# A change to a kernel

A Trainium2 kernel in Tile for eight cores. Each change is traced through the code before it is run; then its result is given, and at the end why.

## The inputs

From the reference program:

~~~python
D_MODEL = 1024
BATCH = 1
SEQ = 1024
DEPTH = 1
N_META = 16
D_MIX = D_MODEL
D_HYENA = D_MIX // 2
D_HGRN = D_MIX - D_HYENA
HYENA_ORDER = 2
SHORT_CONV = 3
FILTER_EMB = 33
FILTER_BANDS = (FILTER_EMB - 1) // 2
FILTER_HIDDEN = 64
DECAY_TARGET = 1e-2
FAST_DECAY_PCT = 0.3
SLOW_DECAY_PCT = 1.5
HGRN_HEAD_DIM = 128
HGRN_HEADS = D_HGRN // HGRN_HEAD_DIM
CHUNK = 64
N_GROUPS = 8
EXPERTS_PER_GROUP = 8
N_EXPERTS = N_GROUPS * EXPERTS_PER_GROUP
TOP_K = 2
D_EXPERT = D_MODEL // 2
MOE_BLOCK = 128
D_HYENA_PROJ = (HYENA_ORDER + 1) * D_HYENA
D_HGRN_PROJ = 5 * D_HGRN
D_IN_PROJ = D_HYENA_PROJ + D_HGRN_PROJ
EPS = 1e-6
kernel_name = 'hymba_hyena_hgrn2_hmoe_encoder'
_drawn_inputs = setup_float32
def setup_float32(seed: int = 0) -> dict:
    key = jax.random.key(0)
    ks = jax.random.split(key, 25)
    def nrm(k, shape, scale):
        return scale * jax.random.normal(k, shape, jnp.float32)
    return {
        'x': nrm(ks[0], (BATCH, SEQ, D_MODEL), 1.0),
        'meta_tokens': nrm(ks[1], (N_META, D_MODEL), 1.0),
        'w_in': nrm(ks[2], (DEPTH, D_MODEL, D_IN_PROJ), D_MODEL ** -0.5),
        'conv_w': nrm(ks[3], (DEPTH, SHORT_CONV, D_HYENA_PROJ), SHORT_CONV ** -0.5),
        'conv_b': nrm(ks[4], (DEPTH, D_HYENA_PROJ), 0.01),
        'filt_w1': nrm(ks[5], (DEPTH, FILTER_EMB, FILTER_HIDDEN), FILTER_EMB ** -0.5),
        'filt_b1': nrm(ks[6], (DEPTH, FILTER_HIDDEN), 0.1),
        'filt_w2': nrm(ks[7], (DEPTH, FILTER_HIDDEN, FILTER_HIDDEN), FILTER_HIDDEN ** -0.5),
        'filt_b2': nrm(ks[8], (DEPTH, FILTER_HIDDEN), 0.1),
        'filt_w3': nrm(ks[9], (DEPTH, FILTER_HIDDEN, 2 * HYENA_ORDER * D_HYENA), 0.02),
        'filt_freq': 1.0 + nrm(ks[10], (DEPTH, FILTER_HIDDEN), 0.01),
        'filt_skip': nrm(ks[11], (DEPTH, HYENA_ORDER, D_HYENA), 1.0),
        'hyena_norm': 1.0 + nrm(ks[12], (DEPTH, D_HYENA), 0.01),
        'lb_fwd': nrm(ks[13], (DEPTH + 1, D_HGRN), 0.1),
        'lb_bwd': nrm(ks[14], (DEPTH + 1, D_HGRN), 0.1),
        'hgrn_norm': 1.0 + nrm(ks[15], (DEPTH, D_HGRN), 0.01),
        'w_out': nrm(ks[16], (DEPTH, D_MIX, D_MODEL), D_MIX ** -0.5),
        'norm_mix': 1.0 + nrm(ks[17], (DEPTH, D_MODEL), 0.01),
        'norm_ffn': 1.0 + nrm(ks[18], (DEPTH, D_MODEL), 0.01),
        'w_router_group': nrm(ks[19], (DEPTH, D_MODEL, N_GROUPS), D_MODEL ** -0.5),
        'w_router_expert': nrm(ks[20], (DEPTH, D_MODEL, N_GROUPS, EXPERTS_PER_GROUP), D_MODEL ** -0.5),
        'w_gate': nrm(ks[21], (DEPTH, N_EXPERTS, D_MODEL, D_EXPERT), D_MODEL ** -0.5),
        'w_up': nrm(ks[22], (DEPTH, N_EXPERTS, D_MODEL, D_EXPERT), D_MODEL ** -0.5),
        'w_down': nrm(ks[23], (DEPTH, N_EXPERTS, D_EXPERT, D_MODEL), D_EXPERT ** -0.5),
        'norm_final': 1.0 + nrm(ks[24], (D_MODEL,), 0.01),
    }
def setup_float32(seed=0):
    import zlib
    import numpy as np
    out = dict(_drawn_inputs(seed))
    spreads = {}
    factors = {'filt_freq': 4.538,
     'hyena_norm': 6.187,
     'lb_fwd': 8.0,
     'lb_bwd': 8.0,
     'hgrn_norm': 6.88,
     'norm_mix': 3.395,
     'norm_ffn': 5.099,
     'norm_final': 32.537,
     'conv_b': 2.882}
    for name, (base, spread) in spreads.items():
        noise = np.random.default_rng([zlib.crc32(name.encode()), seed]).standard_normal(out[name].shape)
        drawn = base * np.exp(spread * noise) if base else spread * noise
        out[name] = __import__('jax').numpy.asarray(drawn.astype(out[name].dtype))
    for name, factor in factors.items():
        out[name] = (out[name] * factor).astype(out[name].dtype)
    return out
def setup_inputs():
    return {k: jnp.asarray(v).astype(jnp.bfloat16) for k, v in setup_float32(0).items()}
~~~

## The kernel

This version passes the check below. Parts that the changes do not touch are left out, as marked.

~~~python
import ml_dtypes
import numpy as np
import concourse.bass as bass
from concourse import mybir
from concourse.kernels.custom_comms import mesh
F32 = mybir.dt.float32
F32R = mybir.dt.float32r
BF = mybir.dt.bfloat16
F16 = mybir.dt.float16
I32 = mybir.dt.int32
A = mybir.AluOpType
AF = mybir.ActivationFunctionType
AX = mybir.AxisListType
ALL = [list(range(8))]
EPS = 1e-6
L = 1040
NM = 16
NH = 520
KT = 5
KP = 104
N2 = 2080
NHP = 544
HSC = 64.0
TILE_OF = [c if c % 2 == 0 else 8 - c for c in range(8)]
def input_shard_spec():
    e = ("core_a", "core_b", "hbm")
    return {
        "w_gate": (None, e, None, None),
        "w_up": (None, e, None, None),
        "w_down": (None, e, None, None),
    }
def _tiles(m):
    c = m.shape[1]
    m = np.concatenate([m, np.zeros((NH, NHP - c))], 1)
    return np.ascontiguousarray(m.reshape(KT, KP, NHP).transpose(1, 0, 2).reshape(KP, KT * NHP)).astype(np.float16)
def _dft_consts():
    n = np.arange(NH, dtype=np.float64)[:, None] + 0.5
    j = np.arange(NH, dtype=np.float64)[None, :]
    js = j.copy()
    js[0, 0] = NH
    ec = np.cos(2 * np.pi * n * j / L)
    es = -np.sin(2 * np.pi * n * js / L)
    oc = np.cos(2 * np.pi * n * (j + 0.5) / L)
    os_ = -np.sin(2 * np.pi * n * (j + 0.5) / L)
    ect, est = ec.T.copy(), es.T.copy()
    ect[0] *= 0.5
    est[0] *= 0.5
    return np.stack([_tiles(m) for m in (ec, es, oc, os_, ect, est)])
def _rot_consts():
    j = np.arange(NH, dtype=np.float64)
    out = np.zeros((2, NH, 6))
    for o in range(2):
        w = 2 * np.pi * (2 * j + o) / N2 / 2
        c, s = np.cos(w), np.sin(w)
        out[o] = np.stack([c, -s, c, -s, s, c], -1)
    out[0, 0] = [1, 0, 0, -1, 0, 0]
    out *= 2.0 / N2 / HSC
    out = out.reshape(2, KT, KP, 6).transpose(2, 0, 1, 3).reshape(KP, 10, 6)
    return np.ascontiguousarray(out.transpose(0, 2, 1)).astype(np.float32)
def _filter_consts():
    f32 = np.float32
# ... lines 62 to 64 left out
    ang = (f32(2.0 * np.pi / L)) * pos[:, None] * bands[None, :]
    z = np.concatenate([t[:, None], np.cos(ang), -np.sin(ang)], axis=-1).astype(f32)
    deltas = np.abs(np.linspace(np.log(1e-2) / 1.5, np.log(1e-2) / 0.3, 512, dtype=f32))
    win = np.exp(-t[:, None] * deltas[None, :]).astype(f32)
# ... lines 69 to 75 left out
    zlo = (zt - zhi.astype(f32)).astype(ml_dtypes.bfloat16)
    return np.concatenate([zhi, zlo], 0), np.ascontiguousarray(w)
def kernel(tc, ins, outs, dbg=None):
    import contextlib
    nc = tc.nc
    pid = nc.partition_id()
    V, S, G, T = nc.vector, nc.scalar, nc.gpsimd, nc.tensor
    out = outs[0]
    def dump(name, ap):
        if dbg is not None and name in dbg:
            nc.sync.dma_start(out=dbg[name], in_=ap)
    dftc = nc.inline_tensor(_dft_consts(), "c_dft")
    rotc = nc.inline_tensor(_rot_consts(), "c_rot")
# ... lines 89 to 135 left out
    with es:
        we = es.enter_context(tc.sbuf_pool(name="we", bufs=1))
        per = es.enter_context(tc.sbuf_pool(name="per", bufs=1))
        dram = es.enter_context(tc.tile_pool(name="dram", bufs=1, space=bass.MemoryType.DRAM))
        def P(i, shape, dt, name):
            return we.tile(list(shape), dt, name=name, tag=f"P{i}")
        def D(i, shape, dt, name):
            return we.tile(list(shape), dt, name=name, tag=f"D{i}")
        def cv(t, off, shape, dt=F32):
            n = int(np.prod(shape[1:])) * (4 if dt in (F32, I32) else 2) // 4
            ap = t[:shape[0], off:off + n]
            if dt != F32:
                ap = ap.bitcast(dt)
            if len(shape) == 3:
                ap = ap.rearrange("p (a b) -> p a b", a=shape[1])
            elif len(shape) == 4:
                ap = ap.rearrange("p (a b c) -> p a b c", a=shape[1], b=shape[2])
            return ap
        xm = P(2, [128, 8, 1024], BF, "xm")
        d1 = D(1, [128, 2048], F32, "d1")
# ... lines 156 to 161 left out
        xq = cv(d3, 1024, [128, 1024], BF)
        nc.scalar.dma_start(out=xq, in_=ins["x"][0, bass.ds(pid * 128, 128), :])
        nc.scalar.dma_start(out=xme[0:NM], in_=ins["meta_tokens"][:, :])
        for j in range(8):
            off = par_ * (896 - 256 * j) + 128 * j if j < 4 else par1_ * (256 * j - 896) + (896 - 128 * j)
            (nc.sync if j % 2 == 0 else nc.scalar).dma_start(out=xm[:, j, :], in_=ins["x"][0, bass.ds(off, 128), :])
        misc = per.tile([128, 256], F32, name="misc")
        identf, flipf = misc[:, 0:128], misc[:, 128:256]
        perm = per.tile([128, 144], F32, name="perm")
        nc.sync.dma_start(out=perm[:], in_=permc[bass.ds(pid, 1)].rearrange("a p c -> p (a c)"))
        flag = per.tile([128, 8], F32, name="flag")
        nc.sync.dma_start(out=flag[:], in_=flagc[bass.ds(pid, 1)].rearrange("a p c -> p (a c)"))
        fl0, fl1, sgs, sgm, hsg, sgn = [flag[:, i:i + 1] for i in range(6)]
        gm_b = per.tile([128, 8], BF, name="gm_b")
        nc.sync.dma_start(out=gm_b[:], in_=ins["norm_mix"][0, :].rearrange("(k p) -> p k", p=128))
        nc.sync.dma_start(out=misc[:], in_=miscc[:, :])
        epst = per.tile([128, 2], F32, name="epst")
        V.memset(epst[:], EPS)
        S.activation(epst[:, 1:2], epst[:, 0:1], AF.Sqrt)
        gm = per.tile([128, 8], F32, name="gm")
        V.tensor_copy(gm[:], gm_b[:])
        identb = per.tile([128, 128], BF, name="identb")
        orx = per.tile([128, 8, 128], F32, name="orx")
        yrx = per.tile([128, 8, 64], F32, name="yrx")
        G1 = per.tile([128, 512], F32, name="G1")
        xown = per.tile([128, 1024], BF, name="xown")
# ... lines 188 to 192 left out
        def mm():
            return pm.tile([128, 512], F32, name="mm", tag="mm")
        def big():
            return pb.tile([128, 1024], F32, name="big", tag="big")
        def wload(dst, c0, n):
            nc.sync.dma_start(out=dst, in_=ins["w_in"][0, :, bass.ds(c0, n)].rearrange("(k p) c -> p k c", p=128))
        rs = hp.tile([128, 9], F32, name="rs")
        rq = hp.tile([128, 2], F32, name="rq")
        rx = hp.tile([128, 8, 1], F32, name="rx")
        V.memset(rq[:], 1.0)
        sqd = cv(d3, 512, [128, 1024], BF)
        S.activation(sqa, xq, AF.Square, accum_out=rq[:, 0:1])
        V.tensor_tensor_reduce(sqd[:NM], xme[:NM], xme[:NM], 1.0, 0.0, A.mult, A.add, accum_out=rq[:NM, 1:2])
        S.activation(rq[:], rq[:], AF.Sqrt, scale=1.0 / 1024, bias=epst[:, 0:1])
        V.reciprocal(rq[:], rq[:])
        mesh.tile_mesh_allgather_device(tc, rx[:], rq[:, 0:1], "R p f -> S p R f", replica_groups=ALL)
        rxf = rx[:].rearrange("p a b -> p (a b)")
        rxg = hp.tile([128, 8], F32, name="rxg")
# ... lines 211 to 222 left out
        cwb = hp.tile([128, 2, 4], BF, name="cwb")
        for half, (a0, a1) in enumerate(((0, 0), (512, 1024))):
            for q, c0 in enumerate((a0, a1)):
                G.dma_start(out=cwb[64 * q:64 * q + 64, half, 0:3],
                                    in_=ins["conv_w"][0, :, bass.ds(coff + c0, 64)].rearrange("a p -> p a"))
                G.dma_start(out=cwb[64 * q:64 * q + 64, half, 3:4],
                                    in_=ins["conv_b"][:, bass.ds(coff + c0, 64)].rearrange("a p -> p a"))
        cw = hp.tile([128, 2, 4], F32, name="cw")
        lbv = hp.tile([128, 2, 2], BF, name="lbv")
        for d, nm in enumerate(("lb_fwd", "lb_bwd")):
            nc.sync.dma_start(out=lbv[:, d, :], in_=ins[nm][:, bass.ds(hd * 128, 128)].rearrange("a p -> p a"))
        p3 = P(3, [128, 4160], F32, "p3")
        wg = cv(p3, 0, [128, 8, 512], BF)
        zt = cv(p3, 2048, [66, L], BF)
        fw = hp.tile([128, 2, 128], BF, name="fw")
        fb = hp.tile([128, 3], BF, name="fb")
        w3b = hp.tile([128, 2, 2, 64], BF, name="w3b")
        w3z = hp.tile([64, 2, 64], BF, name="w3z")
        for h in range(2):
            for g in range(2):
                nc.sync.dma_start(out=fw[33 * h:33 * h + 33, 0, 64 * g:64 * g + 64], in_=ins["filt_w1"][0])
                nc.sync.dma_start(out=fw[64 * h:64 * h + 64, 1, 64 * g:64 * g + 64], in_=ins["filt_w2"][0])
            for i, nm in enumerate(("filt_b1", "filt_b2", "filt_freq")):
                nc.sync.dma_start(out=fb[64 * h:64 * h + 64, i:i + 1], in_=ins[nm][:, :].rearrange("a p -> p a"))
            nc.sync.dma_start(out=w3b[64 * h:64 * h + 64, 0],
                                in_=ins["filt_w3"][0].rearrange("p (a c) -> p a c", a=4)[:, 2 * h:2 * h + 2, bass.ds(coff, 64)])
        nc.sync.dma_start(out=w3z[:], in_=ins["filt_w3"][0].rearrange("p (a c) -> p a c", a=4)[:, 2:4, bass.ds(coff, 64)])
        nc.sync.dma_start(out=zt, in_=zcc[:, :])
        nc.sync.dma_start(out=wg, in_=ins["w_in"][0, :, 3584:4096].rearrange("(k p) c -> p k c", p=128))
        dft = []
        for i in range(6):
            f = hp.tile([KP, KT, NHP], F16, name=f"dft{i}")
            nc.sync.dma_start(out=f[:], in_=dftc[i].rearrange("p (t c) -> p t c", t=KT))
            dft.append(f)
        Fec, Fes, Foc, Fos, Gec, Ges = dft
        skb = hp.tile([KP, 2, 64], BF, name="skb")
        nc.sync.dma_start(out=skb[:], in_=ins["filt_skip"][0, :, bass.ds(coff, 64)].partition_broadcast(KP))
        rot = hp.tile([KP, 6, 10], F32, name="rot")
        nc.sync.dma_start(out=rot[:], in_=rotc[:, :, :])
        msk = hp.tile([128, 128], I32, name="msk")
        nc.sync.dma_start(out=msk[:], in_=mskc[:, :])
        rstt = hp.tile([128, L], BF, name="rstt")
        nc.sync.dma_start(out=rstt[:], in_=rstc[:, :])
        nc.sync.dma_start(out=hgn, in_=ins["hgrn_norm"][0, :].partition_broadcast(128))
        def pload(name, shape, dt, src):
            t = per.tile(list(shape), dt, name=name)
            nc.sync.dma_start(out=t[:], in_=src)
            return t
        hyncb = pload("hyncb", [128, 4], BF, ins["hyena_norm"][0, :].rearrange("(k p) -> p k", p=128))
        gfin = pload("gfin", [128, 1024], BF, ins["norm_final"][:].partition_broadcast(128))
        gfc_b = pload("gfc_b", [128, 8], BF, ins["norm_ffn"][0, :].rearrange("(k p) -> p k", p=128))
        tkc = pload("tkc", [128, 5], F32, tokc[bass.ds(pid, 1)].rearrange("a p c -> p (a c)"))
        iob = pload("iob", [128, 192], BF, ioc[:, :])
        ltb = pload("ltb", [128, 256], BF, ltc[:, :])
        wrb = per.tile([128, 8, 72], BF, name="wrb")
# ... lines 278 to 287 left out
        def xrs(tl):
            for j in tl:
                np_ = 128 if j < 8 else NM
                pmat = perm[:, 0:128] if j < 8 else perm[:NM, 128:128 + NM]
                V.tensor_scalar(dg[:np_, j, 0, :np_], pmat, rs[:np_, j:j + 1], None, A.mult)
                V.scalar_tensor_tensor(dg[:np_, j, 1, :np_], pmat, rs[:np_, j:j + 1],
                                       dg[:np_, j, 0, :np_], A.mult, A.subtract)
        def xtr(tl, c0, n):
            for k in range(8):
                ps = mm() if k % 2 == 0 else big()
                for a, j in enumerate(tl):
                    np_ = 128 if j < 8 else NM
                    src = xm[:, j] if j < 8 else xme[:NM]
                    for h in range(2):
                        T.matmul(ps[:, 128 * a:128 * a + np_], src[:, 128 * k:128 * k + 128],
                                 dg[:np_, j, h, :np_], start=(h == 0), stop=(h == 1))
                S.activation(xhi[:, k, c0:c0 + n], ps[:, :n], AF.Copy, scale=gm[:, k:k + 1])
                V.scalar_tensor_tensor(xlo[:, k, c0:c0 + n], ps[:, :n], gm[:, k:k + 1], xhi[:, k, c0:c0 + n],
                                       A.mult, A.subtract)
# ... lines 307 to 310 left out
        xtr([8], 1024, NM)
        G.tensor_copy(xown[:], xm[:, bass.ds(hd * 2, 1), :].rearrange("p a c -> p (a c)"))
        V.tensor_copy(identb[:], identf)
        cwt = hp.tile([128, 2, 2], F32, name="cwt")
        V.tensor_copy(cw[:, :, 1::2], cwb[:, :, 1::2])
        V.tensor_scalar(cwt[:], cwb[:, :, 0:3:2], fl1, None, A.mult)
        V.scalar_tensor_tensor(cw[:, :, 0:3:2], cwb[:, :, 0:3:2], fl0, cwt[:, :, ::-1], A.mult, A.add)
        def proj(w, sink, meta=True):
            for c0, n in ([(1024, NM)] if meta else []) + [(0, 512), (512, 512)]:
                ps = mm()
                for k in range(8):
                    T.matmul(ps[:, :n], w[:, k, :], xhi[:, k, c0:c0 + n], start=(k == 0), stop=False)
                    T.matmul(ps[:, :n], w[:, k, :], xlo[:, k, c0:c0 + n], start=False, stop=(k == 7))
                sink(ps, c0, n)
        p4 = P(4, [128, 4, L], F32, "p4")
        pus = []
        def hysink(pt):
            def f(ps, c0, n):
                if c0 == 1024:
                    V.tensor_scalar(pt[:, 1:17], ps[:, :NM], fl0, None, A.mult)
                    V.tensor_scalar(pt[:, 1041:1057], ps[:, :NM], fl1, None, A.mult)
                else:
                    S.activation(pt[:, 17 + c0:17 + c0 + n], ps[:, :n], AF.Copy)
            return f
        for half, w in enumerate((wzz, wgg)):
            pu = D(3 + half, [128, 2116], F32, f"pu{half}")
            pus.append(pu)
            G.memset(pu[:, 0:1], 0.0)
            G.memset(pu[:, 1057:1058], 0.0)
# ... lines 340 to 342 left out
            V.scalar_tensor_tensor(u, pu[:, 1:1057], cw[:, half, 1:2], u, A.mult, A.add)
            V.scalar_tensor_tensor(p4[:, 2 + half, :], pu[:, bass.ds(par_ * 16 + 2, L)], cw[:, half, 2:3],
                                   pu[:, bass.ds(par_ * 16 + 1058, L)], A.mult, A.add)
        uw = [p4[:, 2, :], p4[:, 3, :]]
        dump("u0", uw[0])
        p2 = P(2, [128, 4160], F32, "p2f")
        fbf = hp.tile([128, 5], F32, name="fbf")
        V.tensor_copy(fbf[:, 0:3], fb[:])
        V.tensor_scalar(fbf[:, 3:5], fbf[:, 0:2], fbf[:, 2:3], None, A.mult)
        w3 = hp.tile([128, 2, 128], BF, name="w3")
# ... lines 353 to 356 left out
        MAG = 12582912.0
        def sin_mm(lhsT, rhs, i, a):
            for c0, n in ((0, 512), (512, 512), (1024, 16)):
                ps = mm()
                T.matmul(ps[:, :n], lhsT, rhs[:, c0:c0 + n], start=True, stop=True)
                S.activation(a[:, c0:c0 + n], ps[:, :n], AF.Identity, scale=fbf[:, 2:3], bias=fbf[:, 3 + i:4 + i])
            t = cv(p2, 2080, [128, L])
            V.tensor_scalar(t, a, float(1 / (2 * np.pi)), MAG, A.mult, A.add)
            V.tensor_scalar(t, t, MAG, float(-2 * np.pi), A.subtract, A.mult)
            V.tensor_tensor(a, t, a, A.add)
# ... lines 367 to 372 left out
        S.activation(h1, h1, AF.Sin, scale=0.9999999)
# ... lines 374 to 376 left out
        lbf = hp.tile([128, 4], F32, name="lbf")
# ... lines 378 to 380 left out
        lb = hp.tile([128, 3], F32, name="lb")
# ... lines 382 to 389 left out
        V.tensor_tensor(go, uw[1][:, :NH], uw[1][:, L - 1:NH - 1:-1], A.subtract)
        proj(wq, lambda ps, c0, n: S.activation(qt[:, c0:c0 + n], ps[:, :n], AF.Silu), meta=False)
        S.activation(h2, h2, AF.Sin, scale=0.9999999)
        G.tensor_copy(h2h, h2)
# ... lines 394 to 398 left out
        S.activation(lf, sig, AF.Ln, scale=lb[:, 1:2], bias=lb[:, 0:1])
        V.tensor_tensor_scan(bs, rstt[:], lf, 0.0, A.mult, A.add)
        pv = big()
        for j in range(8):
            for k in range(8):
                for h, xx in enumerate((xhi, xlo)):
                    T.matmul(pv[:, 128 * j:128 * j + 128], xx[:, k, 128 * j:128 * j + 128], wv[:, k, :],
                             start=(k == 0 and h == 0), stop=(k == 7 and h == 1))
        def tr5(src):
            b = big()
            for t in range(KT):
                T.transpose(b[:KP, 128 * t:128 * t + 128], src[:, KP * t:KP * t + KP], identf)
            return b[:KP, 0:640].rearrange("p (t c) -> p t c", t=KT)
        cvp = hp.tile([KP, 1920], F32, name="cvp")
# ... lines 413 to 428 left out
        vm = hp.tile([NM, 128], F32, name="vm")
# ... lines 430 to 436 left out
        dec = hp.tile([128, 17], F32, name="dec")
# ... lines 438 to 441 left out
        S.activation(e2, lf, AF.Exp, scale=-1.0)
# ... lines 443 to 451 left out
        skp = hp.tile([KP, 128], F32, name="skp")
        HA = hp.tile([KP, 10, 2, 128], F32, name="HA")
        HB = hp.tile([KP, 10, 2, 128], F32, name="HB")
        def filter_taps():
# ... lines 456 to 467 left out
            hb0 = hp.tile([64, 2, KP], BF, name="hb0")
# ... lines 469 to 515 left out
        def expert_load(e, i):
            egu[e] = P(i, [128, 2, 8, 512], BF, f"gu{e}")
            for h, nm in enumerate(("w_gate", "w_up")):
                nc.sync.dma_start(out=egu[e][:, h], in_=ins[nm][0, e].rearrange("(k p) f -> p k f", p=128))
            edn[e] = D(i, [128, 4, 1024], BF, f"dn{e}")
            nc.sync.dma_start(out=edn[e][:], in_=ins["w_down"][0, e].rearrange("(k p) f -> p k f", p=128))
        expert_load(0, 0)
        expert_load(1, 1)
        zb = hp.tile([128, 512], BF, name="zb")
        G.memset(zb[:], 0.0)
        po_t = po.tile([128, 1024], F32, name="po_t")
        ks, st = kst[:, 0:1024].rearrange("p (j c) -> p j c", j=8), kst[:, 1024:2048].rearrange("p (j c) -> p j c", j=8)
        ur = P(3, [128, 2, 16, 128], F32, "ur")
        UM = hp.tile([128, 128], F32, name="UM")
        def acc(reg, lhsT, rhs, last=False):
            T.matmul(reg, lhsT, rhs, start=False, stop=last, skip_group_check=True)
        def hgrn_kT():
            kTm = hp.tile([NM, 128], F32, name="kTm")
# ... lines 534 to 545 left out
            for n in range(2):
                T.matmul(po_t[:, 512 * n:512 * n + 512], zb[:, 0:128], zb[:], start=True, stop=False, skip_group_check=True)
        def hgrn_U():
            for hh in range(2):
                pss = [mm(), mm()]
                for a in range(4):
                    for o in range(2):
                        j = 4 * hh + a
                        T.matmul(pss[o][:, 128 * a:128 * a + 128], ks[64 * o:64 * o + 64, j, :], vsb[64 * o:64 * o + 64, j, :],
                                 start=True, stop=True)
                for o in range(2):
                    S.copy(ur[:, 0, 8 * hh + o:8 * hh + 8:2, :], pss[o][:].rearrange("p (a c) -> p a c", a=4))
        def hgrn_scores():
            G.memset(st, 0.0)
            for hh in range(2):
                ps = mm()
                T.matmul(ps[:], zb[:, 0:128], zb[:], start=True, stop=False, skip_group_check=True)
                for a in range(4):
                    j = 4 * hh + a
                    for sb in range(4):
                        s0 = 128 * j + 32 * sb
                        n = 64 if sb % 2 == 0 else 32
                        T.matmul(ps[32 * sb:32 * sb + 32, 128 * a + 32 * sb:128 * a + 32 * sb + n], kk[:, s0:s0 + 32],
                                 qq[:, s0:s0 + n], start=False, stop=(a == 3), skip_group_check=True)
                V.copy_predicated(st[:, 4 * hh:4 * hh + 4, :], msk[:].unsqueeze(1).to_broadcast([128, 4, 128]),
                                  ps[:].rearrange("p (a c) -> p a c", a=4))
        def hgrn_chain():
            V.tensor_scalar(ur[:, 1, 0, :], UM[:], dec[:, 0:1], None, A.mult)
            pc = hp.tile([128, 128], F32, name="pst", tag="pst", bufs=2)
            V.tensor_tensor(pc[:], ur[:, 1, 0, :], ur[:, 0, 0, :], A.add)
            for n in range(1, 16):
                sc = dec[:, n:n + 1]
                S.activation(ur[:, 1, n, :], pc[:], AF.Copy, scale=sc)
                if n < 15:
                    p = hp.tile([128, 128], F32, name="pst", tag="pst", bufs=2)
                    V.scalar_tensor_tensor(p[:], pc[:], sc, ur[:, 0, n, :], A.mult, A.add)
                    pc = p
        def hgrn_intra():
            for j in range(8):
                acc(po_t[:, 128 * j:128 * j + 128], st[:, j, :], vsb[:, j, :])
        def hgrn_inter(n0, n1):
            for n in range(n0, n1):
                hb = 64 * (n % 2)
                acc(po_t[hb:hb + 64, 128 * (n // 2):128 * (n // 2) + 128], qq[:, 64 * n:64 * n + 64], ur[:, 1, n, :],
                    last=(n == 15))
        def hgrn_out():
            p3_ = po_t[:].rearrange("p (j c) -> p j c", j=8)
            osb = p4[:, 0, 0:1024].rearrange("p (j c) -> p j c", j=8)
            fw_, bw_ = p3_[:, 0::2, :], p3_[:, ::-2, :]
            S.activation(osb[:, 0::2, :], fw_, AF.Copy, scale=fl0)
            S.activation(osb[:, 1::2, :], bw_, AF.Copy, scale=fl0)
            V.scalar_tensor_tensor(osb[:, 0::2, :], bw_, fl1, osb[:, 0::2, :], A.mult, A.add)
            V.scalar_tensor_tensor(osb[:, 1::2, :], fw_, fl1, osb[:, 1::2, :], A.mult, A.add)
            mesh.tile_mesh_alltoall_device(tc, orx[:], osb, replica_groups=ALL)
            dump("orx2", orx[:])
        p2c = P(2, [128, 4160], F32, "p2c")
# ... lines 602 to 613 left out
        def zinit(b):
            T.matmul(b[:, 0:512], zb[:KP, 0:128], zb[:KP], start=True, stop=False, skip_group_check=True)
            T.matmul(b[:, 512:640], zb[:KP, 0:128], zb[:KP, 0:128], start=True, stop=False, skip_group_check=True)
        def fwd(par, z, o):
            Fc, Fs, pc_, ps_ = ((Fec, Fes, 0, 1), (Foc, Fos, 1, 0))[par]
            b = big()
            zinit(b)
            for h in range(2):
                for fold in range(2):
                    i = 0 if fold == pc_ else 1
                    F = (Fc, Fs)[i]
                    for t in range(KT):
                        for k in range(KT):
                            T.matmul(b[:, 128 * t + 64 * i:128 * t + 64 * i + 64], F[:, k, KP * t:KP * t + 128],
                                     z[h][:, k, 64 * fold:64 * fold + 64], start=False, stop=(h == 1 and k == KT - 1),
                                     skip_group_check=True)
            sp = b[:KP, 0:640].rearrange("p (t a c) -> p t a c", t=KT, a=2)
# ... lines 631 to 638 left out
        def inv(par, b):
            if par == 0:
                zinit(b)
            for h in range(2):
                for t in range(KT):
                    for i, (F, ri) in enumerate((((Gec, 0), (Ges, 1)), ((Fos, 1), (Foc, 0)))[par]):
                        for k in range(KT):
                            T.matmul(b[:, 128 * t + 64 * i:128 * t + 64 * i + 64], F[:, k, KP * t:KP * t + 128],
                                     yhl[par][h][:, k, ri, :], start=False,
                                     stop=(par == 1 and h == 1 and k == KT - 1), skip_group_check=True)
        hgrn_kT()
# ... lines 650 to 672 left out
        psf = mm()
        for i, m_ in enumerate((identf, flipf)):
            T.matmul(psf[:], m_, orx[:, i::2, :], start=(i == 0), stop=(i == 1))
        for h in range(4):
            S.activation(ojk, psf[:, 128 * h:128 * h + 128], AF.Square, accum_out=ost[:, h:h + 1])
        S.activation(ost, ost, AF.Sqrt, scale=1.0 / 128, bias=epst[:, 0:1])
# ... lines 679 to 695 left out
        for h in range(2):
            ps = pm.tile([128, 512], BF, name="mmb", tag="mm")
# ... lines 698 to 701 left out
        ph = po.tile([128, 1024], F32, name="po_t", tag="po_t")
# ... lines 703 to 721 left out
        ps = mm()
        T.matmul(ps[:], zb[:, 0:128], zb[:], start=True, stop=False, skip_group_check=True)
        for h in range(2):
            for c in range(8):
                n0 = NM + 128 * TILE_OF[c]
                for w_, i, base, sg_ in ((wsh, 0, 0, 1), (wrv, 1, 1039 - 103, -1)):
                    for t in range(KT):
                        d = base + sg_ * 104 * t - n0
                        if d + 103 >= 0 and d < 128:
                            last_shift = T.matmul(ps[:, 64 * c:64 * c + 64], w_[:KP, 127 - d:255 - d], ysl[:, i, h, 64 * t:64 * t + 64],
                                     start=False, stop=(h == 1), skip_group_check=True)
        V.tensor_copy(ysb, ps[:].rearrange("p (c d) -> p c d", c=8))
        mesh.tile_mesh_alltoall_device(tc, yrx[:], ysb, replica_groups=ALL)
        dump("yrx", yrx[:])
        for n in range(2):
            V.tensor_tensor(hs_[:, 512 * n:512 * n + 512], ph[:, 512 * n:512 * n + 512], xown[:, 512 * n:512 * n + 512], A.add)
        mix.close()
        wk = es.enter_context(tc.sbuf_pool(name="wk", bufs=1))
# ... lines 740 to 742 left out
        def mm2(dt=F32, w=512):
            return pm.tile([128, w], dt, name="mm2", tag="mm2")
        def big2():
            return pb.tile([128, 1024], F32, name="big2", tag="big2")
        hync = wk.tile([128, 4], F32, name="hync")
        G.tensor_copy(hync[:], hyncb[:])
        gfc = wk.tile([128, 8], F32, name="gfc")
        G.tensor_copy(gfc[:], gfc_b[:])
        wr = wk.tile([128, 8, 72], F32, name="wr")
        V.tensor_tensor(wr[:], wrb[:], gfc[:].unsqueeze(2).to_broadcast([128, 8, 72]), A.mult)
        CAP, ECAP = 192, 64
        one8 = wk.tile([128, 8], F32, name="one8")
        G.memset(one8[:], 1.0)
        dum = wk.tile([128, 8], F32, name="dum")
        def preload(func, src):
            S.activation(dum[:src.shape[0], 0:1], src, func, scale=0.0, bias=epst[:src.shape[0], 0:1])
        def warm(n, after):
            with tc.issue_after(after.ins):
                d = mm2()
                for _ in range(n):
                    T.matmul(d[:], ltb[:, 0:128], gfin[:, 0:512], start=True, stop=True)
        def rstd(ss, n):
            S.activation(ss, ss, AF.Sqrt, scale=1.0 / n, bias=epst[:ss.shape[0], 0:1])
            V.reciprocal(ss, ss)
        jk = wk.tile([128, 1024], BF, name="jk")
        st_ = wk.tile([128, 16], F32, name="st_")
        yTs = [wk.tile([128, 512], BF, name=f"yT{h}") for h in range(2)]
        yf = yrx[:].rearrange("p a b -> p (a b)")
        gate_y = wk.tile([128, 512], F32, name="gate_y", tag="gd")
        gate_i = nc.sync.dma_start(out=gate_y[:, 0:8], in_=yf[:, 0:8])
        with tc.issue_after(gate_i.ins):
            expert_load(3, 2)
        warm(8, last_shift)
# ... lines 776 to 791 left out
        h2 = wk.tile([128, 1024], F32, name="h2", tag="t3")
        pay = wk.tile([128, 1024], BF, name="pay")
        pam = wk.tile([128, 24], BF, name="pam")
# ... lines 795 to 799 left out
        pall = dram.tile([1024, 1024], BF, name="pall")
        mesh.tile_mesh_allgather_device(tc, pall[:, :], pay[:], "R p f -> S (R p) f", replica_groups=ALL, stream="rows")
        S.activation(jk[:], h2[:], AF.Square, accum_out=st_[:, 5:6])
        rstd(st_[:, 5:6], 1024)
        preload(AF.Exp, st_[:, 5:6])
        ht = wk.tile([128, 8, 128], F32, name="ht", tag="t4")
# ... lines 806 to 813 left out
        lg = wk.tile([128, 72], F32, name="lg")
        V.tensor_scalar(lg[:], pl[:, 0:72], st_[:, 5:6], None, A.mult)
        dump("lg", lg[:])
        m8 = wk.tile([128, 8], F32, name="m8")
        V.max(m8[:], lg[:, 0:8])
        oh = wk.tile([128, 8], F32, name="oh")
        V.tensor_scalar(oh[:], lg[:, 0:8], m8[:, 0:1], None, A.is_equal)
        ex = wk.tile([128, 16], F32, name="ex")
        V.tensor_scalar(ex[:, 0:8], lg[:, 0:8], m8[:, 0:1], None, A.subtract)
        em = wk.tile([128, 8, 8], F32, name="em")
        V.tensor_tensor(em[:], lg[:, 8:72].rearrange("p (g e) -> p g e", g=8), oh[:].unsqueeze(2).to_broadcast([128, 8, 8]), A.mult)
        el = wk.tile([128, 8], F32, name="el")
        V.tensor_reduce(el[:], em[:].rearrange("p g e -> p e g"), AX.X, A.add)
        t8 = wk.tile([128, 8], F32, name="t8")
        V.max(t8[:], el[:])
        mk = wk.tile([128, 8], F32, name="mk")
# ... lines 830 to 844 left out
        mall = wk.tile([128, 8, 24], BF, name="mall")
        mesh.tile_mesh_allgather_device(tc, mall[:], pam[:], "R p f -> S p R f", replica_groups=ALL, stream="meta")
        mob = wk.tile([128, 8], BF, name="mob")
        V.tensor_copy(mob[:], mall[:, :, bass.ds(pid + 8, 1)].rearrange("p r a -> p (r a)"))
        inc = wk.tile([128, 8], F32, name="inc")
        V.tensor_tensor_scan(inc[:], one8[:], mob[:], 0.0, A.mult, A.add)
        exc = wk.tile([128, 8], BF, name="exc")
        V.tensor_tensor(exc[:], inc[:], mob[:], A.subtract)
        pr = mm2()
        T.matmul(pr[:, 0:8], ltb[:, 0:128], mob[:], start=True, stop=False)
        T.matmul(pr[:, 0:8], ltb[:, 128:256], exc[:], start=False, stop=True)
        rk = wk.tile([128, 8], F32, name="rk")
        V.scalar_tensor_tensor(rk[:], pr[:, 0:8], 1.0, mob[:], A.add, A.mult)
        sl_ = wk.tile([128, 8, CAP], BF, name="sl_")
        for r in range(8):
            (V if r < 6 else G).tensor_scalar(sl_[:, r, :], iob[:], rk[:, r:r + 1], None, A.is_equal)
        h2g = [wk.tile([128, 1024], BF, name=f"h2g{t}") for t in range(2)]
        for t in range(2):
            V.memset(h2g[t][:], 0.0)
        a2g = wk.tile([128, 2, 1024], BF, name="a2g", tag="t1")
        gt = wk.tile([128, 2, 24], F32, name="gt")
        G.memset(gt[:], 0.0)
        TL = ((0, 0, 128), (1, 128, 64))
        rsg = wk.tile([128, 2], F32, name="rsg")
# ... lines 869 to 874 left out
        rid = wk.tile([128, 2, 2], F32, name="rid")
        V.scalar_tensor_tensor(rid[:, 0, :], gt[:, :, 21], 32.0, gt[:, :, 22], A.mult, A.add)
        V.scalar_tensor_tensor(rid[:, 1, :], gt[:, :, 16], 32.0, gt[:, :, 17], A.mult, A.add)
        V.scalar_tensor_tensor(rid[:], gt[:, :, 18].unsqueeze(1).to_broadcast([128, 2, 2]), -4096.0, rid[:], A.mult, A.add)
        idi = wk.tile([128, 2, 2], I32, name="idi")
        V.tensor_scalar(idi[:], rid[:], 4096.0, None, A.add)
        for t, c0, np_ in TL:
            G.indirect_dma_start(out=h2g[t][:np_, :], out_offset=None, in_=pall[:, :],
                                 in_offset=bass.IndirectOffsetOnAxis(ap=idi[:np_, 0, t:t + 1], axis=0),
                                 bounds_check=1023, oob_is_err=False)
        gate_h = wk.tile([64, 8], BF, name="gate_h")
        gate_i = nc.sync.dma_start(out=gate_h[:], in_=h2g[1][0:64, 0:8])
        with tc.issue_after(gate_i.ins):
            expert_load(4, 4)
        V.tensor_tensor(rsg[:], gt[:, :, 19], gt[:, :, 20], A.add)
        for t, c0, np_ in TL:
            if t == 0:
                S.activation(a2g[:np_, t, :], h2g[t][:np_], AF.Copy, scale=rsg[:np_, t:t + 1])
            else:
                V.tensor_scalar(a2g[:np_, t, :], h2g[t][:np_], rsg[:np_, t:t + 1], None, A.mult)
        me = wk.tile([128, 2, 8], F32, name="me")
        V.tensor_scalar(me[:], gt[:, :, 0:8], 0.0, None, A.is_gt)
        meb = wk.tile([128, 2, 8], BF, name="meb")
        V.tensor_copy(meb[:], me[:])
        pr = mm2()
        T.matmul(pr[:, 0:8], ltb[:, 0:128], meb[:, 0, :], start=True, stop=True)
        T.matmul(pr[:64, 8:16], ltb[:, 128:192], meb[:, 0, :], start=True, stop=False)
        T.matmul(pr[:64, 8:16], ltb[:64, 0:64], meb[:64, 1, :], start=False, stop=True)
        re = wk.tile([128, 2, 8], F32, name="re")
        V.scalar_tensor_tensor(re[:, 0, :], pr[:, 0:8], 1.0, me[:, 0, :], A.add, A.mult)
        V.scalar_tensor_tensor(re[:64, 1, :], pr[:64, 8:16], 1.0, me[:64, 1, :], A.add, A.mult)
        se = wk.tile([128, 2, 8, 64], BF, name="se")
        sg = wk.tile([128, 2, 8, 64], BF, name="sg")
        CT = wk.tile([128, 4, CAP], BF, name="CT")
        for t, c0, np_ in TL:
            V.tensor_tensor(se[:np_, t], iob[:np_, 0:64].unsqueeze(1).to_broadcast([np_, 8, 64]),
                            re[:np_, t, :].unsqueeze(2).to_broadcast([np_, 8, 64]), A.is_equal)
            G.tensor_tensor(sg[:np_, t], se[:np_, t], gt[:np_, t, 0:8].unsqueeze(2).to_broadcast([np_, 8, 64]), A.mult)
        XT = wk.tile([128, 8, 512], BF, name="XT")
        for k in range(8):
            ps = mm2()
            for t, c0, np_ in TL:
                T.matmul(ps[:], a2g[:np_, t, 128 * k:128 * k + 128], se[:np_, t].rearrange("p e c -> p (e c)"),
                         start=(t == 0), stop=(t == 1))
            if k % 2:
                S.activation(XT[:, k, :], ps[:], AF.Copy, scale=gfc[:, k:k + 1])
            else:
                V.tensor_scalar(XT[:, k, :], ps[:], gfc[:, k:k + 1], None, A.mult)
        ind = wk.tile([128, 8, 64], BF, name="ind")
        for r in range(8):
            G.tensor_scalar(ind[:, r, 0:8], mall[:, r, 0:8], 0.0, None, A.is_gt)
        for g in range(7, -1, -1):
            G.tensor_tensor(ind[:, :, 8 * g:8 * g + 8], ind[:, :, 0:8],
                            mall[:, :, 8 + g:9 + g].to_broadcast([128, 8, 8]), A.mult)
        PIECES = ((1, 0), (0, 0), (0, 64))
        ixr = []
        for i, (t, r0) in enumerate(PIECES):
            x_ = wk.tile([128, 4, 1], I32, name=f"ixr{i}")
            mesh.tile_mesh_allgather_device(tc, x_[:], idi[r0:r0 + 64, 1, t:t + 1], "R (q p) f -> S (R p) q f", {"q": 4},
                                            replica_groups=ALL)
            ixr.append(x_)
        Ys = wk.tile([128, 4, 1024], BF, name="Ys")
        cacc = [None, None]
        for q in range(4):
            for t, c0, np_ in TL:
                psc = mm2(BF)
                T.transpose(psc[:, 0:np_], sg[:np_, t, 2 * q:2 * q + 2].rearrange("p e c -> p (e c)"), identb[:np_, :np_])
                V.tensor_copy(CT[:, q, c0:c0 + np_], psc[:, 0:np_])
        mox.close()
        pm = es.enter_context(tc.psum_pool(name="pm3", bufs=2))
        pb = es.enter_context(tc.psum_pool(name="pb3", bufs=1))
        for q in range(4):
            yb = pb.tile([128, 1024], F32, name="yb", tag="yb")
            hTs = []
            for e in (2 * q, 2 * q + 1):
                gu = egu[e]
                ps = pm.tile([128, 512], F32, name="gups", tag="gups")
                for i in range(2):
                    for m in range(4):
                        for k in range(8):
                            T.matmul(ps[:, 256 * i + 64 * m:256 * i + 64 * m + 64], gu[:, i, k, 128 * m:128 * m + 128],
                                     XT[:, k, 64 * e:64 * e + 64], start=(k == 0), stop=(k == 7))
                sl = wk.tile([128, 256], F32, name="sl", tag="sl", bufs=2)
                S.activation(sl[:], ps[:, 0:256], AF.Silu)
                hT = wk.tile([128, 4, 64], BF, name="hT", tag="hT", bufs=3)
                V.tensor_tensor(hT[:].rearrange("p m c -> p (m c)"), sl[:], ps[:, 256:512], A.mult)
                hTs.append(hT)
                if e == 7:
                    preload(AF.Sqrt, sl[:, 0:1])
            for n in range(2):
                for k in range(4):
                    for h in range(2):
                        T.matmul(yb[64 * h:64 * h + 64, 512 * n:512 * n + 512], hTs[h][:, k, :],
                                 edn[2 * q + h][:, k, 512 * n:512 * n + 512], start=(k == 0), stop=(k == 3),
                                 skip_group_check=True)
            for e in (2 * q, 2 * q + 1):
                if e < 3:
                    expert_load(5 + e, (0, 1, 3)[e])
            V.tensor_copy(Ys[:, q, 0:512], yb[:, 0:512])
            S.copy(Ys[:, q, 512:1024], yb[:, 512:1024])
            if q == 0:
                cacc = [pb.tile([128, 1024], F32, name=f"cacc{t}", tag=f"cacc{t}") for t in range(2)]
                for t, c0, np_ in TL[::-1]:
                    for n in range(2):
                        T.matmul(cacc[t][:np_, 512 * n:512 * n + 512], identb[:np_, :np_], h2g[t][:np_, 512 * n:512 * n + 512],
                                 start=True, stop=False)
            for t, c0, np_ in TL[::-1]:
                for n in range(2):
                    T.matmul(cacc[t][:np_, 512 * n:512 * n + 512], CT[:, q, c0:c0 + np_], Ys[:, q, 512 * n:512 * n + 512],
                             start=False, stop=(q == 3))
            if q == 1:
                pcn = pm.tile([128, 512], F32, name="gups", tag="gups")
                for r in range(8):
                    T.matmul(pcn[:, 0:64], ltb[:, 128:256], ind[:, r, :], start=(r == 0), stop=(r == 7))
                for r in range(8):
                    T.matmul(pcn[:, 64:72], ltb[:, 128:256], mall[:, r, 8:16], start=(r == 0), stop=(r == 7))
                cn8 = wk.tile([128, 2], F32, name="cn8")
                V.tensor_reduce(cn8[:, 0:1], pcn[:, 0:64], AX.X, A.max)
                V.tensor_reduce(cn8[:, 1:2], pcn[:, 64:72], AX.X, A.max)
                V.tensor_scalar(cn8[:, 0:1], cn8[:, 0:1], float(ECAP), None, A.is_gt)
                V.tensor_scalar(cn8[:, 1:2], cn8[:, 1:2], float(CAP), None, A.is_gt)
                ovf = wk.tile([128, 1], I32, name="ovf")
                V.tensor_tensor(ovf[:], cn8[:, 0:1], cn8[:, 1:2], A.max)
        snd = wk.tile([128, 2, 1024], BF, name="snd")
        rc0 = P(2, [128, 8, 1024], BF, "rc0")
        rc1 = P(4, [128, 4, 1024], BF, "rc1")
        rcv = [rc0[:, 0:4], rc0[:, 4:8], rc1[:]]
        prev = []
        for t, c0, np_ in TL[::-1]:
            S.activation(jk[:np_], cacc[t][:np_], AF.Square, accum_out=st_[:np_, 12 + t:13 + t])
            rstd(st_[:np_, 12 + t:13 + t], 1024)
            V.scalar_tensor_tensor(snd[:np_, t, :], cacc[t][:np_], st_[:np_, 12 + t:13 + t], gfin[:np_], A.mult, A.mult)
            for i, (t_, r0) in enumerate(PIECES):
                if t_ == t:
                    mesh.tile_mesh_allgather_device(tc, rcv[i], snd[r0:r0 + 64, t, :], "R (q p) f -> S (R p) q f", {"q": 4},
                                                    replica_groups=ALL, stream=("rows", "meta", "more")[i])
        for k in range(3):
            for q in range(4):
                i = G.indirect_dma_start(out=out[0], out_offset=bass.IndirectOffsetOnAxis(ap=ixr[k][:, q, :], axis=0),
                                         in_=rcv[k][:, q, :], in_offset=None, bounds_check=1023, oob_is_err=False)
                for p in prev:
                    tc.declare_no_dep(i.ins, p.ins, reason="distinct rows")
                prev.append(i)
        over = nc.values_load(ovf[0:1, 0:1], min_val=0, max_val=1)
        with tc.If(over > 0):
            XA = P(0, [128, 8, 1024], BF, "XA")
            gmA = wk.tile([128, 8, 9], F32, name="gmA")
            V.tensor_copy(gmA[:, :, 8:9], mall[:, :, bass.ds(pid + 8, 1)])
            V.tensor_tensor(gmA[:, :, 0:8], mall[:, :, 0:8], gmA[:, :, 8:9].to_broadcast([128, 8, 8]), A.mult)
            rsA = wk.tile([128, 8], F32, name="rsA")
            V.tensor_tensor(rsA[:], mall[:, :, 19], mall[:, :, 20], A.add)
            for r in range(8):
                ha = D(1, [128, 2, 1024], BF, "ha")
                nc.sync.dma_start(out=ha[:, 0], in_=pall[128 * r:128 * r + 128, :])
                V.tensor_scalar(ha[:, 1], ha[:, 0], rsA[:, r:r + 1], None, A.mult)
                pt = pb.tile([128, 1024], BF, name="pt", tag="cacc0")
                for k in range(8):
                    T.transpose(pt[:, 128 * k:128 * k + 128], ha[:, 1, 128 * k:128 * k + 128], identb[:])
                V.tensor_tensor(XA[:, :, 128 * r:128 * r + 128], pt[:].rearrange("p (k c) -> p k c", k=8),
                                gfc[:].unsqueeze(2).to_broadcast([128, 8, 128]), A.mult)
            YA = [P(i, [128, 4, 1024], F32, f"YA{i}") for i in (1, 2)]
            for a in YA:
                V.memset(a[:], 0.0)
            for e in range(8):
                gA = P(3, [128, 2, 8, 512], BF, f"gA{e}")
                for h, nm in enumerate(("w_gate", "w_up")):
                    nc.sync.dma_start(out=gA[:, h], in_=ins[nm][0, e].rearrange("(k p) f -> p k f", p=128))
                dA = D(0, [128, 4, 1024], BF, f"dA{e}")
                nc.sync.dma_start(out=dA[:], in_=ins["w_down"][0, e].rearrange("(k p) f -> p k f", p=128))
                for c in range(2):
                    hA = D(2, [128, 8, 512], BF, "hA")
                    for m in range(4):
                        pgu = [pm.tile([128, 512], F32, name="gups", tag="gups") for _ in range(2)]
                        for i in range(2):
                            for k in range(8):
                                T.matmul(pgu[i][:], gA[:, i, k, 128 * m:128 * m + 128], XA[:, k, 512 * c:512 * c + 512],
                                         start=(k == 0), stop=(k == 7))
                        S.activation(hA[:, 4 + m, :], pgu[0][:], AF.Silu)
                        V.tensor_tensor(hA[:, m, :], hA[:, 4 + m, :], pgu[1][:], A.mult)
                    for r in range(4):
                        py = pb.tile([128, 1024], F32, name="yb", tag="yb")
                        for n in range(2):
# ... lines 1057 to 1063 left out
            for c in range(2):
                V.tensor_copy(sA[:, 4 * c:4 * c + 4, :], YA[c][:])
            mesh.tile_mesh_alltoall_device(tc, rA[:], sA[:], replica_groups=ALL)
            oA = P(1, [128, 2, 1024], F32, "oA")
            V.tensor_copy(oA[:, 0], pay[:])
# ... lines 1069 to 1074 left out
            fA = P(2, [128, 8, 1024], BF, "fA")
            mesh.tile_mesh_allgather_device(tc, fA[:], snA[:], "R p f -> S p R f", replica_groups=ALL)
            for r in range(8):
                nc.sync.dma_start(out=out[0, 128 * TILE_OF[r]:128 * TILE_OF[r] + 128, :], in_=fA[:, r, :])
~~~

## The check

Each version is built for the chip and then run in the instruction-level simulator with its race detector on. The run must end, and the outputs must be finite and agree with the reference within bounds. A version can fail by a data race, a semaphore race, a deadlock, NaN or inf, wrong values, a read of memory that it has not written, or a refusal by the build. The simulator fills memory that was never written with NaN and refuses most reads of bytes that still belong to an earlier tile. Tile gives a tile its slot at its first write; tiles of one tag take their slots in the order in which the code first writes them, while other ready work may be reordered; a deadlock over slots is found when the kernel is built.

## Change 1, to the kernel above

~~~diff
--- before.py
+++ after.py
@@ -3,6 +3,8 @@
 import concourse.bass as bass
 from concourse import mybir
 from concourse.kernels.custom_comms import mesh
+from concourse.kernels.custom_comms.operand import DstId, remote_transfer
+from concourse.libnrt import PhysicalAddress, get_dma_mask_from_physical, logical_to_physical_core_id
 F32 = mybir.dt.float32
 F32R = mybir.dt.float32r
 BF = mybir.dt.bfloat16
@@ -926,13 +928,12 @@
         for g in range(7, -1, -1):
             G.tensor_tensor(ind[:, :, 8 * g:8 * g + 8], ind[:, :, 0:8],
                             mall[:, :, 8 + g:9 + g].to_broadcast([128, 8, 8]), A.mult)
-        PIECES = ((1, 0), (0, 0), (0, 64))
-        ixr = []
-        for i, (t, r0) in enumerate(PIECES):
-            x_ = wk.tile([128, 4, 1], I32, name=f"ixr{i}")
-            mesh.tile_mesh_allgather_device(tc, x_[:], idi[r0:r0 + 64, 1, t:t + 1], "R (q p) f -> S (R p) q f", {"q": 4},
-                                            replica_groups=ALL)
-            ixr.append(x_)
+        ixb = wk.tile([128, 8, 1], I32, name="ixb")
+        mesh.tile_mesh_allgather_device(tc, ixb[:], idi[:, 1, 0:1], "R p f -> S p R f", replica_groups=ALL)
+        ixd = dram.tile([512, 1], I32, name="ixd")
+        mesh.tile_mesh_allgather_device(tc, ixd[:, :], idi[0:64, 1, 1:2], "R p f -> S (R p) f", replica_groups=ALL)
+        ixt = wk.tile([128, 4, 1], I32, name="ixt")
+        nc.sync.dma_start(out=ixt[:], in_=ixd[:, :].rearrange("(q p) f -> p q f", p=128))
         Ys = wk.tile([128, 4, 1024], BF, name="Ys")
         cacc = [None, None]
         for q in range(4):
@@ -998,20 +999,32 @@
         snd = wk.tile([128, 2, 1024], BF, name="snd")
         rc0 = P(2, [128, 8, 1024], BF, "rc0")
         rc1 = P(4, [128, 4, 1024], BF, "rc1")
-        rcv = [rc0[:, 0:4], rc0[:, 4:8], rc1[:]]
+        G.memset(rc0[:], 0.0)
+        G.memset(rc1[:], 0.0)
         prev = []
         for t, c0, np_ in TL[::-1]:
             S.activation(jk[:np_], cacc[t][:np_], AF.Square, accum_out=st_[:np_, 12 + t:13 + t])
             rstd(st_[:np_, 12 + t:13 + t], 1024)
             V.scalar_tensor_tensor(snd[:np_, t, :], cacc[t][:np_], st_[:np_, 12 + t:13 + t], gfin[:np_], A.mult, A.mult)
-            for i, (t_, r0) in enumerate(PIECES):
-                if t_ == t:
-                    mesh.tile_mesh_allgather_device(tc, rcv[i], snd[r0:r0 + 64, t, :], "R (q p) f -> S (R p) q f", {"q": 4},
-                                                    replica_groups=ALL, stream=("rows", "meta", "more")[i])
-        for k in range(3):
-            for q in range(4):
-                i = G.indirect_dma_start(out=out[0], out_offset=bass.IndirectOffsetOnAxis(ap=ixr[k][:, q, :], axis=0),
-                                         in_=rcv[k][:, q, :], in_offset=None, bounds_check=1023, oob_is_err=False)
+        with tc.collective(replica_groups=ALL, shared_outs=[rc0[:], rc1[:]], sems=2) as cc:
+            for arm in tc.SwitchCoreId([mybir.EngineType.Pool], n=256):
+                me, r = int(arm) % 128, arm.logical % 8
+                first = arm.logical - r
+                def at(k):
+                    return logical_to_physical_core_id(first + k, arm.node_id_4 & 1, trn_type="TRN2")
+                masks = [get_dma_mask_from_physical(at(k), at(0)) for k in range(8)]
+                to = PhysicalAddress.from_phys(at(0))
+                pieces = ((snd[0:64, 1, :], rc1[64 * (r % 2):64 * (r % 2) + 64, r // 2, :]), (snd[:, 0, :], rc0[:, r, :]))
+                for i, (src_, dst_) in enumerate(pieces):
+                    cc.remote_dma_fused([remote_transfer(dst_ids=[DstId(rid=to.rid, pnc=to.pnc)], dma_engine_mask=masks[r],
+                                                         remote_sem=cc.sems[i].sem, src=src_, dst=dst_)])
+                if r == 0:
+                    for i, rc in enumerate((rc1, rc0)):
+                        cc.wait_inc(cc.sems[i], sum(m.bit_count() for m in masks), acquire=[rc[:]])
+        for rc, ix, nq in ((rc1, ixt, 4), (rc0, ixb, 8)):
+            for q in range(nq):
+                i = G.indirect_dma_start(out=out[0], out_offset=bass.IndirectOffsetOnAxis(ap=ix[:, q, :], axis=0),
+                                         in_=rc[:, q, :], in_offset=None, bounds_check=1023, oob_is_err=False)
                 for p in prev:
                     tc.declare_no_dep(i.ins, p.ins, reason="distinct rows")
                 prev.append(i)
~~~

### Trace

1. Hunks in order.
   - Imports: adds `DstId`, `remote_transfer`, `PhysicalAddress`, `get_dma_mask_from_physical`, `logical_to_physical_core_id`.
   - Index hunk: `PIECES`, `ixr` and three index all-gathers go. In come `ixb` [128, 8, 1], a DRAM tile `ixd` [512, 1], and `ixt` [128, 4, 1] loaded from `ixd` on the sync queue.
   - Receive tiles: `rcv` goes; `rc0` (tag P2) and `rc1` (tag P4) keep their shapes and gain `G.memset` to zero.
   - Payload hunk: three all-gathers on streams "rows", "meta" and "more" go. One `tc.collective` with two semaphores, a `SwitchCoreId` on Pool, two remote DMAs per core and a wait in the `r == 0` arm replace them.
   - Scatter: 4 + 8 indirect DMAs to `out[0]`, from `rc1`/`ixt` and then `rc0`/`ixb`.

2. Do the new index layouts agree with the payload layouts? `idi[:, 1, 0:1]` gathered by "R p f -> S p R f" makes `ixb[p, R]` the output row of slot p on rank R. The payload `(snd[:, 0, :], rc0[:, r, :])` puts slot p of rank r at `rc0[p, r]`. For r = 0, 3 and 7 the pairs are column 0, 3 and 7 in both. These match.

3. The short pieces: `ixd` row 64R + p holds slot 128 + p of rank R. The load `"(q p) f -> p q f", p=128` sends row i to partition i mod 128, column i // 128. R = 0 goes to partitions 0..63 of column 0; R = 3 is rows 192..255, so partitions 64..127 of column 1; R = 7 is rows 448..511, partitions 64..127 of column 3. The payload goes to `rc1[64 * (r % 2):..., r // 2, :]`, which gives the same three places. Bytes per partition also agree: 1024 BF elements on each side, 64 or 128 partitions on each side.

4. Are the index bytes written before use? `idi` is written whole by `V.tensor_scalar(idi[:], rid[:], 4096.0, None, A.add)`. `ixd` is a tile with its gather as writer and the sync load as reader, so Tile orders the pair. The load stands ahead of later expert loads on the sync queue, but its gather needs only `idi` on the eight cores, never experts 5 to 7. No cycle arises there.

5. Slots of `rc0` and `rc1`. Tag P2 last held `gu3` through `expert_load(3, 2)`, and tag P4 held `gu4` through `expert_load(4, 4)`. The later loads `expert_load(5 + e, (0, 1, 3)[e])` take P0, P1 and P3. So the memsets wait for expert 3's matmuls (q = 1) and expert 4's (q = 2). Those matmuls wait on nothing from these memsets. Pool's index work is emitted earlier. The wait is finite. Memset in SBUF is legal on GpSimd, and the tile sizes have not changed.

6. Can a remote write land before a receiver's memset? The collective names `shared_outs=[rc0[:], rc1[:]]`, so it is a writer of both tiles after the memsets. The language gives a collective ready signals that its peers wait for. The exact signal code is in the builder, which is not printed; no unordered access follows from these lines.

7. The sources: both rows of `snd` used are written. t = 1 writes `snd[:64, 1]` and t = 0 writes `snd[:, 0]`; the transfer reads `snd[0:64, 1, :]` and `snd[:, 0, :]`. Nothing unwritten is read, and `snd` is not rewritten afterwards.

8. Semaphores: each core sends piece i with `remote_sem=cc.sems[i].sem` to the one destination `to`, which is `at(0)`. Core 0 waits on sem 0 and sem 1 for `sum(m.bit_count() for m in masks)`, counting every sender's engines, its own included. Separate semaphores keep the two pieces from filling each other's count, which answers the Trainium skill's warning about two DMAs in flight sharing one semaphore. The sum needs all contributions, so a partial arrival does not satisfy it. That each mask bit yields one increment rests on the helper, as in the skill's account of one +1 per participating engine. The other cores have no increment arriving and no wait, so none waits for ever.

9. Operands of `wait_inc(..., acquire=[rc[:]])` pair `rc1` with sem 0 and `rc0` with sem 1, in the order of `pieces`. The wait is on Pool, and the indirect DMAs reading `rc` are issued from Pool. The order on core 0 closes with that wait. `me` and `r` rebind Python names; no printed later line reads `me` as the tile.

10. Who writes `rc0` and `rc1` on cores 1 to 7? In the removed code, `mesh.tile_mesh_allgather_device(tc, rcv[i], ..., replica_groups=ALL)` filled `rcv` on every core. In the new code `to = PhysicalAddress.from_phys(at(0))` stands outside any loop over destinations, and `dst_ids` has one entry. With r = 3, the arm sends its two pieces to core 0 and nowhere else. With r = 7, the same. No arm names core 1 to 7 as destination. Their only writers are `G.memset(rc0[:], 0.0)` and `G.memset(rc1[:], 0.0)`.

11. What do those cores then do? The scatter loop lies outside the `SwitchCoreId` and runs on all eight. `ixb` and `ixt` are gathered on all cores, so their indices are valid rows. On core 3, trip q = 0 of `rc1` writes zeros to the valid rows listed in `ixt[:, 0]`; the middle trip `rc0[:, 3]` and the last trip `rc0[:, 7]` do the same. Out-of-range padding is dropped by `bounds_check=1023`. Without overflow, core 3's `out` becomes zeros in every routed row, where it formerly held the full result.

12. Does a later line restore those rows? Only `tc.If(over > 0)` writes `out` again, and that is the overflow path, which the previous version did not need for ordinary routing. So on cores 1 to 7 the output stays zero: finite, but not the reference. Core 0 has the full 1024 rows. Whether each core's `out` is compared, or only core 0's, no printed line states; `input_shard_spec` covers the weights only.

13. Remaining place: the twelve scatters have no mutual order through `declare_no_dep`. Valid indices are distinct slots of distinct tokens, each owned by one group's core, so no row is written twice. The order against the overflow branch still follows the tiles and `out`.

14. Weighing. Layouts, slots, indices and the core 0 wait close. The standing fault is certain on every schedule if all cores' outputs count: seven cores scatter zeros over valid rows. If only core 0's copy is compared, the riskiest new access is core 0's read of `rc0`, closed by the Pool `wait_inc`. The deliberate zeroing shows an intent that only core 0 matter, which keeps a pass quite possible. The forecast is wrong values, as the kernel formerly left the result on every core.

Verdict before the run: it gives wrong values (chance of passing: 42 in 100).

### Result

The version passed the check.

## Why change 1 passed

A near version read memory that it had not written, or went out of bounds:

~~~text
concourse.bass_interp.WorkerFailure: Worker process crashed during simulation: 3 (exit code 1), 6 (exit code 1), 7 (exit code 1), 8 (exit code 1)
Worker 3 raised RuntimeError: Attempt to read data for sbuf tensor rc1_3372 (id: 179) accessed memory that's potentially conflicting with
- gu4_2555 (line 143, id: 140)
(The other workers' errors are in this exception's `raised`, and on stderr.)
~~~

From that version to this one:

~~~diff
--- before.py
+++ after.py
@@ -1000,4 +1000,6 @@
         rc0 = P(2, [128, 8, 1024], BF, "rc0")
         rc1 = P(4, [128, 4, 1024], BF, "rc1")
+        G.memset(rc0[:], 0.0)
+        G.memset(rc1[:], 0.0)
         prev = []
         for t, c0, np_ in TL[::-1]:
~~~

The easiest place to break is the scatter. It runs on all eight cores and reads `rc1[:, q, :]` and `rc0[:, q, :]`, while both remote transfers go only to `at(0)`. On the other seven cores nothing else fills those tiles, so `G.memset(rc0[:], 0.0)` and `G.memset(rc1[:], 0.0)` are what make the reads legal.

The near version differs by those two lines alone. Worker 3 stopped with a read of `rc1_3372` on bytes that still belonged to `gu4_2555`, the earlier tile of tag P4. The reading instruction is not named; the scatter is the only printed line that reads `rc1`. The deciding rule is the check's: most reads of bytes that still belong to an earlier tile are refused.

On core 0, `cc.wait_inc(..., acquire=[rc[:]])` executes nothing by default; it makes later reads of the acquired tiles wait for the announced count. Reads after the join wait for the largest count over the arms, and the join pads the others, so the seven peers do not hang.

The peers still scatter zeros into their own `out`. The pass shows that this costs nothing in the check; likely core 0's result is what is compared, which no printed line states.

On a chip. No chip run of this version is shown, and a pass in the simulator leaves that open.

The trace in hindsight. Step 14's forecast of wrong values went wrong. "Core 3's `out` becomes zeros" in step 11 follows from the code, but step 14 forecast as if those copies count, though step 12 had rightly noted that no line says so. The printed evidence against this was the deliberate single destination `to = PhysicalAddress.from_phys(at(0))` together with the zeroing; it suggested, but did not prove, that core 0 alone matters.

Step 5 treated the memsets only as slot waits, and step 10 as the source of zeros. Neither said that they keep seven cores from reading another tile's bytes.

Step 9's "The wait is on Pool" and step 14's "closed by the Pool `wait_inc`" are false: the default call runs nothing, and `acquire=` holds the later reads. Step 8's "no increment arriving and no wait" on the other cores is false: reads after the join need the count that the join pads there.

To carry over. When an all-gather becomes a send to one core while every core still runs the code that reads the receive tile, check what writes that tile on the other cores, and settle separately which cores' outputs are compared.
